# A change to a kernel

A Trainium2 kernel in raw Bass. Each change is traced through the code before it is run; then its result is given, and at the end why.

## The inputs

From the reference program:

~~~python
D_MODEL = 1024
BATCH = 1
SEQ = 256
DEPTH = 2
N_EVEN = (DEPTH + 1) // 2
N_ODD = DEPTH // 2
D_PLE = 256
D_FF = 2816
EPS = 1e-6
N_NORMS = 5
NEG_BIG = -1e30
F_MIN = 1e-6
LB_MAX = 0.999
A_HEADS = 8
A_HEAD_DIM = 64
A_WIDTH = A_HEADS * A_HEAD_DIM
A_CHUNK = 128
B_HEADS = 4
B_KEY_DIM = 128
B_VAL_DIM = 128
B_KW = B_HEADS * B_KEY_DIM
B_VW = B_HEADS * B_VAL_DIM
B_CHUNK = 64
EVEN_IN = 2 * A_WIDTH + 2 * B_KW + 2 * B_VW
EVEN_OUT = A_WIDTH + B_VW
C_HEADS = 8
C_NOPE = 128
C_ROPE = 64
C_V = 128
C_QK = C_NOPE + C_ROPE
Q_LORA = 384
KV_LORA = 256
ODD_IN = Q_LORA + KV_LORA + C_ROPE
ATTN_BLOCK = 128
ROPE_THETA = 10000.0
ATTN_SCALE = C_QK ** -0.5
DEPTH_2 = 1
ATTN_HEADS = 6
ATTN_HEAD_DIM = 64
ATTN_WIDTH = ATTN_HEADS * ATTN_HEAD_DIM
MOBA_BLOCK = 256
MOBA_TOPK = 3
MOBA_QUERY_CHUNK = 64
SSD_HEADS = 6
SSD_HEAD_DIM = 64
SSD_WIDTH = SSD_HEADS * SSD_HEAD_DIM
SSD_GROUPS = 2
SSD_STATE = 128
SSD_CONV = 4
SSD_CHUNK = 128
XBC_WIDTH = SSD_WIDTH + 2 * SSD_GROUPS * SSD_STATE
def setup_inputs(seed=0):
    out = dict(first_inputs(seed))
    for name, value in second_inputs(seed + 1).items():
        if name != "x":
            out[name + "_2"] = value
    return out
def setup_inputs(seed=0):
    import zlib
    import numpy as np
    out = dict(_drawn_inputs(seed))
    spreads = {}
    factors = {'gmlp_v_norm': 8.0,
     'gmlp_b_s': 8.0,
     'hgrn_out_norm': 8.0,
     'mla_q_a_norm': 8.0,
     'mla_kv_a_norm': 8.0,
     'mla_q_norm': 8.0,
     'mla_k_norm': 8.0,
     'conv_b_2': 7.12,
     'd_skip_2': 23.657,
     'ssd_norm_2': 15.111,
     'norm_ffn_2': 2.918,
     'norm_mix_2': 3.086,
     'dt_bias_2': 2.812,
     'a_log_2': 3.428,
     'pool_scale_2': 8.0}
    for name, (base, spread) in spreads.items():
        noise = np.random.default_rng([zlib.crc32(name.encode()), seed]).standard_normal(out[name].shape)
        drawn = base * np.exp(spread * noise) if base else spread * noise
        out[name] = __import__('jax').numpy.asarray(drawn.astype(out[name].dtype))
    for name, factor in factors.items():
        out[name] = (out[name] * factor).astype(out[name].dtype)
    return out
~~~

## The kernel

This version passes the check below. Parts that the changes do not touch are left out, as marked.

~~~python
import math
from contextlib import ExitStack
import concourse.bass as bass
from concourse import mybir
class Steps:
    def __init__(self, sem, names, calls=1):
        self.sem, self.names, self.calls, self.said = sem, names, calls, 0
    def after(self, name, call=0):
        return call * len(self.names) + self.names.index(name) + 1
    def done(self, instruction, name, call=0):
        self.said += 1
        assert self.said == self.after(name, call), (name, self.names[(self.said - 1) % len(self.names)])
        instruction.then_inc(self.sem, 1)
def build_block(nc, io, out):
    f32, f32r, i32 = mybir.dt.float32, mybir.dt.float32r, mybir.dt.int32
    ALU, ACT, AX = mybir.AluOpType, mybir.ActivationFunctionType, mybir.AxisListType
    P = 128
    T, D = io["x"].shape[1:]
    TT = T // P
    KT = D // P
    FF = io["ffn_w_gate"].shape[3]
    HC = 256
    NCH = FF // HC
    EPS = 1e-6
    assert T == 256 and D == 1024 and FF % HC == 0
    SLOT = 2048
    RING = 3
    FFN_SLOTS = 3 * NCH
# ... lines 29 to 31 left out
    for name in PLAN:
        base.append(total)
# ... lines 34 to 37 left out
    for name in PLAN:
        call_base.append([])
        bank_base.append([])
        for c, n in enumerate(FEATURES_OF[name]):
            call_base[-1].append(calls_so_far)
            bank_base[-1].append(banks_so_far)
# ... lines 44 to 48 left out
    with ExitStack() as stack:
        def sb(name, shape, dt=f32):
            return stack.enter_context(nc.sbuf_tensor(name, shape, dt))
        def sem(name):
            return stack.enter_context(nc.semaphore(name))
        SPARE = 10240
        SUM1, SUM2, SUM3, HIGH1, HIGH2, HIGH3 = (1536 + SLOT * i for i in range(6))
        MIX = 1536 + 6 * SLOT
# ... lines 57 to 62 stand in the diff
        x = sb("x_rows", [P, TT, D])
        xn = sb("xn", [P, TT, D])
# ... lines 65 to 68 left out
        prod_h = sb("prod_h", [P, 2, T], f32r)
        prod_l = sb("prod_l", [P, 2, T], f32r)
# ... lines 71 to 77 left out
        ones = sb("ones", [P, P])
        mean_sq = sb("mean_sq", [P, TT])
        rstd = sb("rstd", [P, TT])
        minus_half = sb("minus_half", [P, 16])
# ... lines 82 to 90 stand in the diff
        ssd_gain = sb("ssd_gain", [P, 384])
        pool_gain = sb("pool_gain", [P, 256])
# ... lines 93 to 102 left out
        arena = sb("arena", [P, 20552])
        ps = stack.enter_context(nc.psum_tensor("ps", [P, 8, 512], f32))
        def bank(b, w=512):
            return ps[:, b, 0:w]
# ... lines 107 to 112 left out
        weights_used = sem("weights_used")
# ... lines 114 to 120 left out
        cols_ready = sem("cols_ready")
# ... lines 122 to 134 left out
        prod_ready = sem("prod_ready")
        prod_turned = sem("prod_turned")
        blocks_ready = sem("blocks_ready")
        blocks_out = sem("blocks_out")
        blocks_moved = sem("blocks_moved")
        prod_high = sem("prod_high")
        prod_low = sem("prod_low")
# ... lines 142 to 144 left out
        sum_loaded = [sem(f"sum_loaded{j}") for j in range(2)]
        sum_ready, sum_high, sum_low = sem("sum_ready"), sem("sum_high"), sem("sum_low")
# ... lines 147 to 153 stand in the diff
            def __init__(self, s):
                self.sem, self.n = s, 0
# ... lines 156 to 159 left out
        act_link, dve_link, pool_link = Chain(act_chain), Chain(dve_chain), Chain(pool_chain)
# ... lines 161 to 171 left out
        for s, name in enumerate(PLAN):
# ... lines 173 to 175 left out
                    width[base[s] + j] = 3 * 384
            if name == "hybrid":
                for j in range(2):
# ... lines 179 to 194 stand in the diff
        summed = [base[s] + PLACE["sum", g] for s, name in enumerate(PLAN) if name == "ffn" for g in PAIRS]
        spare = {base[s] + u: u for s in range(1, len(PLAN)) if PLAN[s - 1] == "ple" for u in range(2)}
# ... lines 197 to 202 left out
        def split_high(act, n):
# ... lines 204 to 209 left out
            if n in summed:
                act.wait_ge(last_sum_ready, summed.index(n) + 1)
# ... lines 212 to 217 left out
        def split_low(dve, n):
            if n < 2:
                for j, (ready, done) in enumerate(((first_high, first_low), (high_ready, split_ready))):
                    dve.wait_ge(ready, n + 1)
                    nc.vector.tensor_tensor(first_part(wl, n, j), first_part(raw, n, j), first_part(wh, n, j).bitcast(f32),
                                            ALU.subtract).then_inc(done, 1)
                return
            dve.wait_ge(high_ready, n + 1)
            nc.vector.tensor_tensor(low_of(n)[:, 0:width[n]], raw[:, n % RING, 0:width[n]],
                                    high_of(n)[:, 0:width[n]].bitcast(f32), ALU.subtract)\
              .then_inc(split_ready, 1)
        class Ahead:
            def __init__(self, split):
                self.split, self.n = split, 0
            def through(self, eng, n):
                while self.n <= min(n, total - 1):
                    self.split(eng, self.n)
                    self.n += 1
            def before(self, eng, n):
                self.through(eng, n + RING - 1)
        act_ahead, dve_ahead = Ahead(split_high), Ahead(split_low)
# ... lines 239 to 263 left out
        def project_out(pe, s, c, n, by_halves=True, rest=None, order=(0, 1, 2, 3)):
            for j in range(4):
# ... lines 266 to 270 left out
                for i, (kk, half, tt) in enumerate(pieces):
# ... lines 272 to 276 left out
                    if j == 1 and i == 3 and rest is not None:
                        rest()
                m.then_inc(weights_used, 1)
        def load_square(sp, n, w, order=(0, 1, 2, 3)):
            v = w.rearrange("(k p) n -> p k n", p=P)
            for s, b in enumerate(order):
# ... lines 283 to 289 left out
        def rows_product(pe, n, outs, first_of=None, halfway=None, after_k=None):
            for half in range(2):
                take_slot(pe, n + half)
                for kk in range(4):
                    if first_of is not None and kk % 2 == 0:
# ... lines 295 to 298 left out
                    if after_k is not None:
                        after_k(4 * half + kk)
                if half == 0 and halfway is not None:
                    halfway()
        def columns_product(pe, n, outs, w, first_of=None, halfway=None):
            for half in range(2):
                take_slot(pe, n + half)
                for kk in range(4):
                    if first_of is not None and kk % 2 == 0:
                        turned_by(pe, first_of, 0, 2 * half + kk // 2 + 1)
                    for j, o in enumerate(outs):
                        m = by_columns(o, 4 * half + kk, n + half, kk, w, j * P, half + kk == 0, half + kk == 4)
                m.then_inc(weights_used, 1)
                if half == 0 and halfway is not None:
# ... lines 313 to 403 left out
        def half_tile_dve(dve, s, tt, u, gain):
# ... lines 405 to 408 left out
            for k in range(4 * u, 4 * u + 4):
                m = nc.vector.scalar_tensor_tensor(out=htl[:, k, tt * P:(tt + 1) * P], in0=ps[:, 2 * tt + u, (k % 4) * P:(k % 4 + 1) * P],
                                                   scalar=cols[:, gain + k:gain + k + 1], in1=hth[:, k, tt * P:(tt + 1) * P].bitcast(f32),
                                                   op0=ALU.mult, op1=ALU.subtract)
            m.then_inc(cols_low, 1)
        def norm_act(act, s, gain, banks=(0, 1, 2, 3)):
# ... lines 415 to 420 left out
            elif PLAN[s] == "hybrid":
# ... lines 422 to 424 left out
            elif gain is not None:
# ... lines 426 to 452 left out
        def norm_dve(dve, s, gain, banks=(0, 1, 2, 3)):
# ... lines 454 to 459 left out
            elif PLAN[s] == "hybrid":
# ... lines 461 to 477 left out
        def rms_row_pe(pe, r, b):
            pe.wait_ge(r_steps, 3 * r + 1)
            for tt in range(TT):
                m = nc.tensor.matmul(ps[:, b, tt * P:(tt + 1) * P], ones[:, :], r_diag[:, tt, :], start=True, stop=True)
# ... lines 482 to 500 left out
        def ffn_load(sp, n, f, w_gate, w_up, w_down):
# ... lines 502 to 507 left out
            def down(slot, k0):
                v = raw_view(slot, 2, D)
                return [(v[:, j:j + 1, :], d[:, k0 + j:k0 + j + 1, :]) for j in range(2)]
            def load_far(sp, q, c):
                if q > 0:
                    sp.wait_ge(sums_used, 3 * q)
                for half, at in ((0, SUM1), (1, SUM3)):
                    v = arena[:, at:at + SLOT].rearrange("p (k n) -> p k n", k=4)
# ... lines 516 to 518 left out
            for i, (kind, c) in enumerate(ORDER):
                j = n + i
                if kind in ("a", "b"):
                    pieces = gate_up(raw_view(j, 4, 2 * HC), "ab".index(kind), c * HC)
                elif kind == "d":
                    pieces = down(j, 2 * c)
                elif kind == "b11":
                    pieces = gate_up(raw_view(j, 4, 2 * HC), 0, c * HC)
                elif kind == "b21":
                    pieces = gate_up(raw_view(j, 4, 2 * HC), 1, c * HC)
                elif kind == "b22":
# ... lines 530 to 534 left out
                elif kind != "sum":
                    if j == 2:
                        sp.wait_ge(raw_loaded[0], 32)
                    load_slot(sp, j, pieces)
                for q, g in enumerate(PAIRS):
# ... lines 540 to 546 stand in the diff
            return (1, 2) if c - 2 in PAIRS else (0, 1)
        def far(c):
            return c - 1 in PAIRS
        def mixed(j):
            return arena[:, MIX + 512 * j:MIX + 512 * (j + 1)].rearrange("p (k t) -> p k t", k=4)
        near_1, far_1 = (xn[:, t, 512:1024] for t in range(2))
        far_0 = arena[:, FAR_ROWS:FAR_ROWS + 2 * HC]
        diag = arena[:, R_DIAG:R_DIAG + TT * P].rearrange("p (t n) -> p t n", t=TT)
        def product_rows(c, tt):
            if far(c):
                return (far_0, far_1)[tt]
            if c in PAIRS:
                return (bank(0), near_1)[tt]
            return bank(gate_banks(c)[tt])
        def row_scale(c, tt):
            return 1.0 if far(c) or (c in PAIRS and tt == 1) else rstd[:, tt:tt + 1]
# ... lines 563 to 569 stand in the diff
            def gate_up(place, k, banks=(0, 1)):
                m = by_rows([bank(b) for b in banks], k, place, k % 4, 2 * HC, k == 0, k == KT - 1)
                if k % 4 == 3:
                    m.then_inc(weights_used, 1)
            def down(c, halfway=None):
                first, last, place = c == 0, c == NCH - 1, n + PLACE["d", c]
                h, l = (last_h, last_l) if last else product_home(c)
                pe.wait_ge(prod_low, f * NCH + TURN.index(c) + 1)
                take_slot(pe, place)
                pieces = [(kk, tt, half) for kk in range(2) for tt in range(TT) for half in range(2)]
                if last:
                    pieces.sort(key=lambda v: (v[1], v[2]) if s == FINAL else v[2])
                for i, (kk, tt, half) in enumerate(pieces):
                    at = kk * D + half * 512
                    m = product(bank(4 + 2 * tt + half), h[:, tt, kk * P:(kk + 1) * P], l[:, tt, kk * P:(kk + 1) * P],
                                wh[:, place % RING, at:at + 512], wl[:, place % RING, at:at + 512],
                                first and kk == 0, last and kk == 1)
                    if last and s == FINAL and i in (3, 5):
                        m.then_inc(final_ready, 1)
                    elif last and i == 3:
                        m.then_inc(half_ready, 1)
                    if halfway is not None and i == 3:
                        halfway()
                m.then_inc(weights_used, 1)
            def turn_product(b=2):
                for tt in range(TT):
                    for kk in range(2):
                        at = tt * HC + kk * P
                        m = nc.tensor.transpose(ps[:, b, at:at + P], prod[:, tt, kk * P:(kk + 1) * P], ident[:, :])
                m.then_inc(prod_turned, 1)
# ... lines 600 to 603 left out
            def first_by_features(pe):
# ... lines 605 to 626 left out
                for b in range(4):
# ... lines 628 to 631 left out
                    elif b in (0, 2) or s == 0:
# ... lines 633 to 639 left out
            def first_by_tiles(pe):
                for tt in range(TT):
# ... lines 642 to 653 left out
                            m.then_inc(weights_used, 1)
                    if tt == 0:
# ... lines 656 to 673 stand in the diff
                    w = slice(kk * 512, (kk + 1) * 512)
                    m = product(bank(b), rows_h(kk), rows_l(kk), w_h[:, w], w_l[:, w], first and kk == 0, last and kk == 3, not first)
# ... lines 676 to 682 left out
            def of_slot(kind, c):
                p = n + PLACE[kind, c]
                take_slot(pe, p)
                return wh[:, p % RING, :], wl[:, p % RING, :]
            def of_sum(high, low):
                return arena_r[:, high:high + SLOT], arena_r[:, low:low + SLOT]
# ... lines 689 to 694 stand in the diff
                pe.wait_ge(prod_ready, f * NCH + TURN.index(c - 1) + 1)
                quarter(0, *near[0], *of_slot("b11", c), True, True).then_inc(weights_used, 1)
# ... lines 697 to 699 left out
                quarter(0, *near[1], *of_slot("b21", c), False, True).then_inc(weights_used, 1)
                pe.wait_ge(sum_low, 3 * q + 3)
# ... lines 702 to 732 stand in the diff
                if s + 1 in ple_of:
# ... lines 734 to 745 stand in the diff
                for tt in tiles or product_tiles(c):
                    if far(c):
                        act.wait_ge(combined, 5 * pair_of(c - 1) + (4, 3)[tt])
                    elif c in PAIRS:
                        act.wait_ge(prod_ready, f * NCH + TURN.index(c))
                        if tt == 1:
                            act.wait_ge(combined, 5 * pair_of(c) + 5)
                    else:
                        act.wait_ge(weights_used, n + PLACE["b", c] + 1)
                    nc.scalar.activation(silu_g[:, tt, :], product_rows(c, tt)[:, 0:HC], ACT.Silu, scale=row_scale(c, tt)).then_inc(silu_ready, 1)
# ... lines 756 to 780 stand in the diff
                act.wait_ge(mix_ready, f + 1)
                nc.scalar.activation(arena_r[:, MIX_HIGH:MIX_HIGH + 4 * 512], arena[:, MIX:MIX + 4 * 512], ACT.Copy)
                v = arena_r[:, MIX_HIGH + 4 * 512:MIX_HIGH + 5 * 512].rearrange("p (k t) -> p k t", k=4)
                nc.scalar.activation(v, rows_turned[:, 4:KT, P:T], ACT.Copy).then_inc(mix_high, 1)
            def sum_high_of(c, j, high, at):
                act.wait_ge(sum_ready, 3 * pair_of(c) + j)
                nc.scalar.activation(arena_r[:, high:high + SLOT], arena[:, at:at + SLOT], ACT.Copy).then_inc(sum_high, 1)
            def evict(c, j):
                if j == 0:
                    act.wait_ge(weights_used, n + PLACE["b11", c] + 1)
# ... lines 791 to 794 left out
            def through(kind, c):
                act_ahead.through(act, n + PLACE[kind, c])
# ... lines 797 to 803 left out
            if s == 0:
                act.wait_ge(cols_turned, 2)
                nc.scalar.activation(cols[:, MIX2:ROWS_A], ps[:, 5, MIX2:ROWS_A], ACT.Copy).then_inc(cols_ready, 1)
                nc.scalar.activation(conv_cols[:, :], ps[:, 5, P:P + ROWS_B], ACT.Copy).then_inc(cols_ready, 1)
# ... lines 808 to 874 stand in the diff
            def multiply(c):
                for i, tt in enumerate(product_tiles(c)):
                    dve.wait_ge(silu_ready, TT * (f * NCH + TURN.index(c)) + i + 1)
                    m = nc.vector.scalar_tensor_tensor(out=prod[:, tt, :], in0=product_rows(c, tt)[:, HC:2 * HC], scalar=row_scale(c, tt),
                                                       in1=silu_g[:, tt, :], op0=ALU.mult, op1=ALU.mult)
# ... lines 880 to 893 stand in the diff
                                        high[:, :, :].bitcast(f32), ALU.subtract).then_inc(prod_low, 1)
            def pair_of(c):
                return len(PAIRS) * f + PAIRS.index(c)
            def row_diagonals():
                rms(dve, s)
                for tt in range(TT):
                    m = nc.vector.tensor_scalar(diag[:, tt, :], ident[:, :], rstd[:, tt:tt + 1], None, ALU.mult)
                m.then_inc(mix_diag, 1)
            def turned_rows():
                dve_link(dve, nc.vector.tensor_tensor(rows_turned, hth[:, :, :].bitcast(f32), htl[:, :, :].bitcast(f32), ALU.add))
# ... lines 904 to 910 stand in the diff
                dve_link(dve, nc.vector.tensor_tensor(mixed(1), mixed(0), a11, ALU.subtract))
                nc.vector.tensor_tensor(mixed(3), mixed(1), a12, ALU.add).then_inc(mix_ready, 1)
            def mix_low_parts():
                dve.wait_ge(mix_high, f + 1)
                nc.vector.tensor_tensor(arena_r[:, MIX:MIX + 4 * 512], arena[:, MIX:MIX + 4 * 512],
                                        arena_r[:, MIX_HIGH:MIX_HIGH + 4 * 512].bitcast(f32), ALU.subtract)
                at = MIX_HIGH + 4 * 512
                nc.vector.tensor_tensor(arena_r[:, MIX + 4 * 512:MIX + 5 * 512].rearrange("p (k t) -> p k t", k=4), rows_turned[:, 4:KT, P:T],
                                        arena_r[:, at:at + 512].bitcast(f32).rearrange("p (k t) -> p k t", k=4), ALU.subtract).then_inc(mix_low, 1)
            def raw_of(kind, c):
                p = n + PLACE[kind, c]
                dve.wait_ge(raw_loaded[p % RING], 32 * loads_through(p))
                return raw[:, p % RING, :]
            def sum_of(at):
                return arena[:, at:at + SLOT]
            def far_sum(c):
                q = pair_of(c)
                for loaded in sum_loaded:
                    dve.wait_ge(loaded, 32 * (q + 1))
                nc.vector.tensor_tensor(sum_of(SUM3), sum_of(SUM3), sum_of(SUM1), ALU.add).then_inc(sum_ready, 1)
            def near_sums(c):
                q = pair_of(c)
                w = raw_of("b11", c)
                dve.wait_ge(sum_ready, 3 * q + 1)
                dve.wait_ge(mix_low, f + 1)
                nc.vector.tensor_tensor(sum_of(SUM1), sum_of(SUM1), w, ALU.add).then_inc(sum_ready, 1)
                nc.vector.tensor_tensor(sum_of(SUM2), sum_of(SUM3), w, ALU.add).then_inc(sum_ready, 1)
            def last_sum(c):
                p = n + PLACE["sum", c]
                dve.wait_ge(split_ready, p - RING + 1)
                dve.wait_ge(sum_ready, 3 * pair_of(c) + 3)
                nc.vector.tensor_tensor(raw[:, p % RING, :], sum_of(SUM2), raw_of("b21", c), ALU.add).then_inc(last_sum_ready, 1)
            def sum_low_of(c, j, high, at):
                dve.wait_ge(sum_high, 3 * pair_of(c) + j)
                if j == 1:
                    dve.wait_ge(sum_ready, 3 * pair_of(c) + 3)
                if j == 3:
                    dve.wait_ge(last_sum_ready, pair_of(c) + 1)
                nc.vector.tensor_tensor(arena_r[:, at:at + SLOT], arena[:, at:at + SLOT], arena_r[:, high:high + SLOT].bitcast(f32),
                                        ALU.subtract).then_inc(sum_low, 1)
            def combine(c, j):
                q = 5 * pair_of(c)
                if j == 0:
                    dve.wait_ge(evicted, 2 * pair_of(c) + 2)
                    m = nc.vector.tensor_tensor(far_1, far_1, bank(3), ALU.subtract)
                elif j == 1:
                    dve.wait_ge(sums_used, 3 * pair_of(c) + 3)
                    m = nc.vector.tensor_tensor(near_1, near_1, bank(1), ALU.add)
                elif j == 2:
                    dve.wait_ge(combined, q + 2)
                    m = nc.vector.tensor_tensor(far_1, far_1, near_1, ALU.subtract)
                elif j == 3:
                    dve.wait_ge(weights_used, n + PLACE["b22", c] + 1)
                    m = nc.vector.tensor_tensor(far_0, bank(2), near_1, ALU.subtract)
                else:
                    dve.wait_ge(weights_used, n + PLACE["sum", c] + 1)
                    m = nc.vector.tensor_tensor(near_1, near_1, bank(3), ALU.add)
                m.then_inc(combined, 1)
            def through(kind, c):
                dve_ahead.through(dve, n + PLACE[kind, c])
# ... lines 971 to 976 left out
            if s == 0:
                dve.wait_ge(cols_ready, 3)
                nc.vector.tensor_tensor(lb[:, 0, :], cols[:, LB:LB + 4], cols[:, LB:LB + 4], ALU.subtract).then_inc(lb_steps, 1)
            multiply(0)
            row_diagonals()
            if s == 0:
                dve.wait_ge(lb_steps, 2)
                dve_link(dve, nc.vector.reciprocal(lb[:, 2, :], lb[:, 1, :]))
                dve_link(dve, nc.vector.tensor_tensor(lb[:, 2, :], lb[:, 2, :], lb[:, 1, :], ALU.mult))
# ... lines 986 to 1007 stand in the diff
                    combine(c, 2)
                    combine(c, 3)
                    multiply(c + 1)
# ... lines 1011 to 1053 stand in the diff
                turn_dve(dve, s + 1, 0, 2, dst=p_low, dst_h=p_high, banks=(3,))
            if s != FINAL:
                add_result(dve, s, 0.5 if f < 4 else 1.0)
        rows_turned = arena[:, SUM2:SUM2 + KT * T].rearrange("p (k t) -> p k t", k=KT)
# ... lines 1058 to 1060 left out
        last_h, last_l = hth[:, KT - 2:KT, :], htl[:, KT - 2:KT, :]
# ... lines 1062 to 1068 left out
        final_sq = arena[:, 1536:1536 + TT * D].rearrange("p (t n) -> p t n", t=TT)
        last_sq = arena[:, 4096:4097]
# ... lines 1071 to 1077 left out
        p_rows = arena[:, 0:TT * HC].rearrange("p (t n) -> p t n", t=TT)
        ple_sq = arena[:, 1536:1536 + TT * D].rearrange("p (t n) -> p t n", t=TT)
        gained = arena[:, 5120:5120 + TT * D].rearrange("p (t n) -> p t n", t=TT)
        ple_ms = arena[:, 4096:4096 + 2 * TT]
        ple_warm = arena[:, 4104:4105]
        ple_rs = arena[:, 4100:4100 + TT]
        gain_row = arena[:, 512:512 + D]
# ... lines 1085 to 1095 left out
        def ple_pe(pe, s, l):
# ... lines 1097 to 1101 left out
            for tt in range(TT):
                for kk in range(2):
                    for half in range(2):
                        c = kk * D + half * 512
                        m = product(bank(2 * tt + half), p_high[:, kk, tt * P:(tt + 1) * P], p_low[:, kk, tt * P:(tt + 1) * P],
# ... lines 1107 to 1123 left out
            for tt in range(TT):
                for j in (2, 3):
# ... lines 1126 to 1129 left out
                    for i, (kk, half) in enumerate(pieces):
# ... lines 1131 to 1145 left out
        def ple_act(act, s, l):
# ... lines 1147 to 1151 left out
            nc.scalar.activation(ple_warm, ones[:, 0:1], ACT.Sigmoid)
# ... lines 1153 to 1239 left out
        def repeated(v, axis, n):
            v = v.unsqueeze(axis)
            return v.broadcast_to([n if i == axis else d for i, d in enumerate(v.shape)])
# ... lines 1243 to 2435 left out
        def hybrid_act(act, s):
# ... lines 2437 to 2486 left out
            def row_high(j):
                act.wait_ge(HA_PE.sem, HA_PE.after(f"rows_turned{j}"))
# ... lines 2489 to 2529 left out
        def hybrid_dve(dve, s):
# ... lines 2531 to 2629 left out
            def low(k, n_k, src):
                return nc.vector.tensor_tensor(htl[:, k:k + n_k, :].rearrange("p k t -> p (k t)"), src,
                                               hth[:, k:k + n_k, :].bitcast(f32).rearrange("p k t -> p (k t)"), ALU.subtract)
# ... lines 2633 to 2712 left out
        def load_rows(q, which):
            for dst, at, v in which:
                q.dma_start(dst[at:at + v.shape[0], :], v).then_inc(gains_rows_loaded if v is PARAM_ROWS[0][2] else rows_loaded, 16)
# ... lines 2716 to 2742 left out
        def final_act(act):
            for tt, o, at, name in ((0, slice(0, D), mean_sq[:, 0:1], "0"), (1, slice(0, HD), mean_sq[:, 1:2], "1a"),
                                    (1, slice(HD, D), last_sq, "1b")):
                act.wait_ge(FIN_DVE.sem, FIN_DVE.after("sum" + name))
# ... lines 2747 to 2784 left out
        def _(pool):
# ... lines 2786 to 2792 left out
            nc.gpsimd.memset(ones[:, :], 1.0).then_inc(consts_ready, 1)
# ... lines 2794 to 2807 left out
        def _(act):
            load_rows(act, PARAM_ROWS)
            act.wait_ge(cols_turned, 1)
            nc.scalar.activation(cols[:, 0:MIX2], ps[:, 7, 0:MIX2], ACT.Copy).then_inc(cols_ready, 1)
            act.wait_ge(cols_ready, 1)
# ... lines 2813 to 2829 left out
        def _(dve):
            dve.wait_ge(cols_ready, 1)
# ... lines 2832 to 2883 left out
~~~

## The check

Each version is built for the chip and then run in the instruction-level simulator with its race detector on. The run must end, and the outputs must be finite and agree with the reference within bounds. A version can fail by a data race, a semaphore race, a deadlock, NaN or inf, wrong values, a read of memory that it has not written, or a refusal by the build. The simulator fills memory that was never written with NaN and refuses most reads of bytes that still belong to an earlier tile.

## Change 1, to the kernel above

~~~diff
--- before.py
+++ after.py
@@ -57,6 +57,7 @@
         MIX_HIGH = MIX + 5 * 4 * P
         FAR_ROWS = MIX_HIGH + 5 * 4 * P
         R_DIAG = FAR_ROWS + 2 * HC
+        MOVED = R_DIAG + TT * P
         raw = sb("raw", [P, RING, SLOT])
         wh = sb("wh", [P, RING, SLOT], f32r)
         wl = sb("wl", [P, RING, SLOT], f32r)
@@ -82,9 +83,8 @@
         p_high = sb("p_high", [P, 2, T], f32r)
         p_low = sb("p_low", [P, 2, T], f32r)
         prod_blocks = xn[:, 0, 0:512]
-        bounce = nc.dram_tensor("bounce", [P, 512], f32).ap()
+        bounce = [nc.dram_tensor(f"bounce{j}", [P, 512], f32).ap() for j in range(2)]
         prod_moved = xn[:, 1, 0:512]
-        moved_tiles = prod_moved.rearrange("p (q g t) -> p g q t", q=4, g=4)
         vnorm = sb("vnorm", [P, 512])
         onorm = sb("onorm", [P, 128])
         qk_norm = sb("qk_norm", [P, 2, 64])
@@ -147,7 +147,7 @@
         last_sum_ready = sem("last_sum_ready")
         sums_used = sem("sums_used")
         mix_diag, mix_row, mix_ready = sem("mix_diag"), sem("mix_row"), sem("mix_ready")
-        mix_high, mix_low = sem("mix_high"), sem("mix_low")
+        mix_taken, mix_high, mix_low = sem("mix_taken"), sem("mix_high"), sem("mix_low")
         evicted, combined = sem("evicted"), sem("combined")
         act_chain, dve_chain, pool_chain = sem("act_chain"), sem("dve_chain"), sem("pool_chain")
         class Chain:
@@ -179,16 +179,18 @@
                     width[base[s] + 2 + j] = 4 * 384
                     width[base[s] + 4 + j] = 4 * 262
         PAIRS = (3, 7)
-        ORDER = [("a", 0), ("b", 0), ("a", 1), ("b", 1), ("d", 0)]
-        waiting, c = [1], 2
-        while c < NCH - 1:
+        ORDER, waiting, c = [], [], 0
+        while c < NCH:
             if c in PAIRS:
                 ORDER += [("b11", c), ("b21", c), ("b22", c), ("d", waiting.pop(0)), ("sum", c)]
-                waiting, c = [c + 1, c], c + 2
+                waiting, c = waiting + [c + 1, c], c + 2
             else:
-                ORDER += [("a", c), ("b", c)] + [("d", w) for w in waiting]
-                waiting, c = [c], c + 1
-        ORDER += [("a", c), ("b", c)] + [("d", w) for w in waiting] + [("d", c)]
+                ORDER += [("a", c), ("b", c)]
+                if len(waiting) > 1:
+                    ORDER.append(("d", waiting.pop(0)))
+                waiting, c = waiting + [c], c + 1
+        LAST_DOWN = [ORDER[-1][1]] + waiting
+        ORDER += [("d", w) for w in waiting]
         assert len(ORDER) == FFN_SLOTS
         PLACE = {what: i for i, what in enumerate(ORDER)}
         TURN = [c for kind, c in ORDER if kind == "d"]
@@ -540,7 +542,9 @@
                     if i == PAIR_LOADS[g]:
                         sp.wait_ge(weights_used, n + 2)
                         load_far(sp, len(PAIRS) * f + q, g)
-        PAIR_LOADS = {g: (7 if q == 0 else PLACE["d", PAIRS[0]]) for q, g in enumerate(PAIRS)}
+        PAIR_LOADS = {g: max(6, PLACE["a", g - 1]) for g in PAIRS}
+        def early_low(c, k):
+            return TURN.index(c) - 2 > TURN.index(k) + 1
         def gate_banks(c):
             if c == 1:
                 return (2, 3)
@@ -563,7 +567,11 @@
         def product_tiles(c):
             return (1, 0) if far(c) else (0, 1)
         def product_home(c):
-            return (p_high, p_low) if far(c) else (prod_h, prod_l)
+            return (p_high, p_low) if TURN.index(c) % 2 else (prod_h, prod_l)
+        def moved_home(c):
+            return arena[:, MOVED:MOVED + 512] if TURN.index(c) % 2 else prod_moved
+        def moved_tiles(c):
+            return moved_home(c).rearrange("p (q g t) -> p g q t", q=4, g=4)
         def prod_tiles(v):
             return v[:, :, :].rearrange("p t (k q m) -> p (t k) q m", k=2, q=4)
         def ffn_pe(pe, n, s, f):
@@ -656,18 +664,20 @@
                         turn_tile(pe, s, 1, 0)
                         turn_tile(pe, s, 1, 1)
             def plain(c, between=None):
+                if c - 2 in PAIRS:
+                    pe.wait_ge(combined, 5 * (len(PAIRS) * f + PAIRS.index(c - 2)) + 4)
+                elif c > 1:
+                    pe.wait_ge(prod_ready, f * NCH + TURN.index(0 if c == 2 else c - 1) + 1)
                 for half, kind in enumerate("ab"):
                     take_slot(pe, n + PLACE[kind, c])
                     for kk in range(4):
                         gate_up(n + PLACE[kind, c], 4 * half + kk, gate_banks(c))
                     if half == 0 and between is not None:
                         between()
-            def turn_first():
-                pe.wait_ge(prod_ready, f * NCH + 1)
-                turn_product(0)
+            def spread_rstd():
                 pe.wait_ge(mix_diag, f + 1)
                 for tt in range(TT):
-                    m = nc.tensor.matmul(ps[:, 1, tt * P:(tt + 1) * P], ones[:, :], diag[:, tt, :], start=True, stop=True)
+                    m = nc.tensor.matmul(ps[:, 7, tt * P:(tt + 1) * P], ones[:, :], diag[:, tt, :], start=True, stop=True)
                 m.then_inc(mix_row, 1)
             def quarter(b, rows_h, rows_l, w_h, w_l, first, last):
                 for kk in range(4):
@@ -689,6 +699,7 @@
             def pair(c):
                 q = len(PAIRS) * f + PAIRS.index(c)
                 near = [of_tile(v, 0, 0) for v in (hth, htl)], [of_tile(v, 0, 1) for v in (hth, htl)]
+                pe.wait_ge(prod_ready, f * NCH + TURN.index(c - 1))
                 pe.wait_ge(mix_low, f + 1)
                 pe.wait_ge(sum_low, 3 * q + 1)
                 quarter(3, *of_mix(2), *of_sum(HIGH3, SUM3), True, True).then_inc(sums_used, 1)
@@ -702,31 +713,27 @@
                 quarter(1, *of_mix(1), *of_sum(HIGH2, SUM2), True, True).then_inc(sums_used, 1)
                 pe.wait_ge(evicted, 2 * q + 2)
                 quarter(2, *of_mix(3), *of_slot("b22", c), False, True).then_inc(weights_used, 1)
-                down(c - 1)
+                down(ORDER[PLACE["b22", c] + 1][1])
                 pe.wait_ge(combined, 5 * q + 1)
                 quarter(3, *of_mix(4), *of_slot("sum", c), False, True).then_inc(weights_used, 1)
-                pe.wait_ge(combined, 5 * q + 4)
             if after_ple(s):
                 first_by_tiles(pe)
             else:
                 first_by_features(pe)
-            plain(1, turn_first)
-            if s == 0:
-                pe.wait_ge(cols_ready, 3)
-            down(0)
-            pe.wait_ge(prod_ready, f * NCH + 2)
-            pe.wait_ge(mix_ready, f + 1)
-            waiting, c = [1], 2
+            plain(1, spread_rstd)
+            c = 2
             while c < NCH - 1:
                 if c in PAIRS:
                     pair(c)
-                    waiting, c = [c + 1, c], c + 2
+                    c += 2
                 else:
                     plain(c)
-                    for w in waiting:
-                        down(w)
-                    pe.wait_ge(prod_ready, f * NCH + TURN.index(c) + 1)
-                    waiting, c = [c], c + 1
+                    if c == 2:
+                        pe.wait_ge(mix_taken, f + 1)
+                        if s == 0:
+                            pe.wait_ge(cols_ready, 3)
+                    down(ORDER[PLACE["b", c] + 1][1])
+                    c += 1
             def turn_last():
                 pe.wait_ge(prod_ready, (f + 1) * NCH)
                 turn_product()
@@ -734,12 +741,10 @@
                     pe.wait_ge(p_loaded, 16 * (ple_of[s + 1] + 1))
                     turn_bank(0, 2, p_rows, 3)
             plain(NCH - 1)
-            if len(waiting) == 1:
-                down(waiting[0], turn_last)
-            else:
-                down(waiting[0])
-                turn_last()
-                down(waiting[1])
+            for w in LAST_DOWN[:-2]:
+                down(w)
+            turn_last()
+            down(LAST_DOWN[-2])
             down(NCH - 1)
         def ffn_act(act, n, s, f):
             def silu(c, tiles=None):
@@ -756,25 +761,25 @@
             def pair_of(c):
                 return len(PAIRS) * f + PAIRS.index(c)
             def moves(c):
-                return f * (NCH - 2) + TURN.index(c)
+                return f * (NCH - 1) + TURN.index(c) + 1
             def move_out(c):
                 act.wait_ge(blocks_ready, moves(c))
-                act.dma_start(bounce, prod_blocks).then_inc(blocks_out, 16)
+                act.dma_start(bounce[TURN.index(c) % 2], prod_blocks).then_inc(blocks_out, 16)
             def move_in(c):
                 act.wait_ge(blocks_out, 16 * moves(c))
                 if TURN.index(c) > 1:
-                    act.wait_ge(prod_low, f * NCH + TURN.index(c))
-                act.dma_start(prod_moved.rearrange("p (q c) -> p q c", q=4),
-                              bounce.rearrange("(q n) (r c) -> (n r) q c", q=4, r=4)).then_inc(blocks_moved, 16)
+                    act.wait_ge(prod_low, f * NCH + TURN.index(c) - 1)
+                act.dma_start(moved_home(c).rearrange("p (q c) -> p q c", q=4),
+                              bounce[TURN.index(c) % 2].rearrange("(q n) (r c) -> (n r) q c", q=4, r=4)).then_inc(blocks_moved, 16)
             def moved(c):
                 act.wait_ge(blocks_moved, 16 * moves(c))
             def high(c):
                 moved(c)
-                if not far(c) and PLACE["d", c] > 4:
-                    act.wait_ge(weights_used, n + max(PLACE["d", w] for w in TURN[:TURN.index(c)] if not far(w)) + 1)
-                nc.scalar.activation(prod_tiles(product_home(c)[0]), moved_tiles, ACT.Copy).then_inc(prod_high, 1)
+                if TURN.index(c) > 1:
+                    act.wait_ge(weights_used, n + PLACE["d", TURN[TURN.index(c) - 2]] + 1)
+                nc.scalar.activation(prod_tiles(product_home(c)[0]), moved_tiles(c), ACT.Copy).then_inc(prod_high, 1)
             def high_turned(i, b, to):
-                act.wait_ge(prod_turned, 2 * f + i)
+                act.wait_ge(prod_turned, f + i)
                 nc.scalar.activation(to[:, :, :], bank(b).rearrange("p (t k) -> p t k", t=TT), ACT.Copy)\
                   .then_inc(prod_high, 1)
             def mix_high_parts():
@@ -808,67 +813,66 @@
                 act.wait_ge(lb_steps, 1)
                 nc.scalar.activation(lb[:, 1, :], lb[:, 0, :], ACT.Exp).then_inc(lb_steps, 1)
             rms(act, s)
+            def next_of(c):
+                return TURN[TURN.index(c) + 1]
             silu(0)
-            through("d", 0)
-            high_turned(1, 0, prod_h)
+            act_ahead.through(act, n + 4)
+            move_out(0)
             act_ahead.through(act, n + 5)
+            move_in(0)
             silu(1)
+            high(0)
             act_ahead.through(act, n + 6)
             move_out(1)
+            move_in(1)
             mix_high_parts()
-            move_in(1)
-            act_ahead.through(act, n + 7)
-            high(1)
-            late, c = None, 2
+            c = 2
             while c < NCH - 1:
                 if c in PAIRS:
+                    k = ORDER[PLACE["b22", c] + 1][1]
                     evict(c, 0)
-                    high(c - 1)
-                    through("d", c - 1)
+                    high(next_of(k))
+                    through("d", k)
                     evict(c, 1)
                     through("sum", c)
                     silu(c + 1)
                     act_ahead.through(act, n + PLACE["sum", c] + 1)
                     move_out(c + 1)
-                    silu(c, (0,))
+                    silu(c)
                     move_in(c + 1)
                     act_ahead.through(act, n + PLACE["sum", c] + 2)
-                    silu(c, (1,))
+                    move_out(c)
                     act_ahead.through(act, n + PLACE["sum", c] + 3)
-                    high(c + 1)
-                    move_out(c)
-                    act_ahead.through(act, n + PLACE["sum", c] + 4)
+                    if early_low(c, k):
+                        high(TURN[TURN.index(c) - 2])
                     move_in(c)
-                    late, c = c, c + 2
+                    c += 2
                     continue
-                pair_next = c + 1 in PAIRS
-                if pair_next:
+                k = ORDER[PLACE["b", c] + 1][1]
+                if c + 1 in PAIRS:
                     sum_high_of(c + 1, 1, HIGH3, SUM3)
-                    through("b11", c + 1)
+                act_ahead.through(act, n + PLACE["a", c] + 3)
+                if c + 1 in PAIRS:
                     sum_high_of(c + 1, 2, HIGH1, SUM1)
                     sum_high_of(c + 1, 3, HIGH2, SUM2)
-                elif late is None:
-                    through("a", c + 1)
+                high(next_of(k))
                 silu(c)
-                if late is not None:
-                    high(late)
-                    through("a", c + 1)
-                    late = None
-                through(*(("b21", c + 1) if pair_next else ("b", c + 1)))
+                act_ahead.through(act, n + PLACE["b", c] + 3)
                 move_out(c)
-                if pair_next:
-                    through("b22", c + 1)
+                act_ahead.through(act, n + PLACE["d", k] + 3)
                 move_in(c)
-                if not pair_next:
-                    through("d", c)
-                    high(c)
                 c += 1
+            act_ahead.through(act, n + PLACE["a", c] + 3)
+            if len(LAST_DOWN) < 5:
+                high(LAST_DOWN[1])
             silu(c)
-            if late is not None:
-                high(late)
+            for k, after in zip(LAST_DOWN, LAST_DOWN[2:-1]):
+                act_ahead.through(act, n + PLACE["d", k] + 2)
+                high(after)
             act_ahead.through(act, n + FFN_SLOTS)
-            high_turned(2, 2, last_h)
+            high_turned(1, 2, last_h)
             if s + 1 in ple_of:
+                act.wait_ge(prod_low, f * NCH + NCH - 2)
                 turn_act(act, s + 1, 0, 2, dst=p_high, banks=(3,))
             act_ahead.before(act, n + FFN_SLOTS - 1)
         def ffn_dve(dve, n, s, f):
@@ -880,14 +884,14 @@
                 m.then_inc(prod_ready, 1)
             def turn_blocks(c):
                 dve.wait_ge(prod_ready, f * NCH + TURN.index(c) + 1)
-                if TURN.index(c) > 1:
-                    dve.wait_ge(blocks_out, 16 * (f * (NCH - 2) + TURN.index(c) - 1))
+                if TURN.index(c) > 0:
+                    dve.wait_ge(blocks_out, 16 * (f * (NCH - 1) + TURN.index(c)))
                 nc.vector.transpose(prod_blocks.rearrange("p (r g t) -> p g r t", r=4, g=4),
                                     prod[:, :, :].rearrange("p t (k n r) -> p (t k) r n", k=2, r=4)).then_inc(blocks_ready, 1)
             def low(c):
                 h, l = product_home(c)
                 dve.wait_ge(prod_high, f * NCH + TURN.index(c) + 1)
-                nc.vector.tensor_tensor(prod_tiles(l), moved_tiles, prod_tiles(h).bitcast(f32), ALU.subtract).then_inc(prod_low, 1)
+                nc.vector.tensor_tensor(prod_tiles(l), moved_tiles(c), prod_tiles(h).bitcast(f32), ALU.subtract).then_inc(prod_low, 1)
             def low_turned(c, b, to, high):
                 dve.wait_ge(prod_high, c + (f * NCH + 1))
                 nc.vector.tensor_tensor(to[:, :, :], bank(b).rearrange("p (t k) -> p t k", t=TT),
@@ -904,7 +908,10 @@
             def mix_rows():
                 v = rows_turned
                 dve.wait_ge(mix_row, f + 1)
-                dve_link(dve, nc.vector.tensor_tensor(v, v, repeated(bank(1, T), 1, KT), ALU.mult))
+                nc.vector.tensor_tensor(v, v, repeated(bank(7, T), 1, KT), ALU.mult).then_inc(mix_taken, 1)
+            def mix():
+                v = rows_turned
+                dve.wait_ge(mix_taken, f + 1)
                 a11, a12, a21, a22 = (v[:, 4 * half:4 * half + 4, tt * P:(tt + 1) * P] for tt in range(TT) for half in range(2))
                 nc.vector.tensor_tensor(mixed(2), a11, a21, ALU.subtract)
                 dve_link(dve, nc.vector.tensor_tensor(mixed(0), a21, a22, ALU.subtract))
@@ -986,22 +993,25 @@
                 dve_link(dve, nc.vector.tensor_tensor(lb[:, 0, :], lb[:, 2, :], lb[:, 2, :], ALU.subtract))
                 dve_link(dve, nc.vector.tensor_scalar(lb[:, 0, :], lb[:, 0, :], 0.0, 0.999, ALU.max, ALU.min))
                 dve_link(dve, nc.vector.tensor_scalar(lb[:, 1, :], lb[:, 0, :], -1.0, 1.0, ALU.mult, ALU.add))
+            def next_of(c):
+                return TURN[TURN.index(c) + 1]
+            turn_blocks(0)
             dve_ahead.through(dve, n + 4)
             turned_rows()
-            low_turned(0, 0, prod_l, prod_h)
+            mix_rows()
             dve_ahead.through(dve, n + 5)
-            mix_rows()
+            mix()
             multiply(1)
             turn_blocks(1)
-            far_sum(PAIRS[0])
+            low(0)
             dve_ahead.through(dve, n + 6)
             mix_low_parts()
-            dve_ahead.through(dve, n + 7)
-            low(1)
-            late, c = None, 2
+            c = 2
             while c < NCH - 1:
                 if c in PAIRS:
-                    through("d", c - 1)
+                    k = ORDER[PLACE["b22", c] + 1][1]
+                    low(next_of(k))
+                    through("d", k)
                     combine(c, 0)
                     through("sum", c)
                     combine(c, 1)
@@ -1011,43 +1021,39 @@
                     turn_blocks(c + 1)
                     dve_ahead.through(dve, n + PLACE["sum", c] + 1)
                     combine(c, 4)
-                    dve_ahead.through(dve, n + PLACE["sum", c] + 2)
                     multiply(c)
                     turn_blocks(c)
-                    low(c + 1)
-                    dve_ahead.through(dve, n + PLACE["sum", c] + 4)
-                    late, c = c, c + 2
+                    dve_ahead.through(dve, n + PLACE["sum", c] + 3)
+                    if early_low(c, k):
+                        low(TURN[TURN.index(c) - 2])
+                    c += 2
                     continue
-                pair_next = c + 1 in PAIRS
-                if pair_next:
-                    if c + 1 != PAIRS[0]:
-                        far_sum(c + 1)
+                k = ORDER[PLACE["b", c] + 1][1]
+                if c + 1 in PAIRS:
+                    far_sum(c + 1)
                     near_sums(c + 1)
-                    sum_low_of(c + 1, 1, HIGH3, SUM3)
-                    through("b11", c + 1)
-                elif late is None:
-                    through("a", c + 1)
+                else:
+                    dve_ahead.through(dve, n + PLACE["a", c] + 3)
+                low(next_of(k))
                 multiply(c)
                 turn_blocks(c)
-                if late is not None:
-                    low(late)
-                    through("a", c + 1)
-                    late = None
-                if pair_next:
+                if c + 1 in PAIRS:
+                    sum_low_of(c + 1, 1, HIGH3, SUM3)
+                    dve_ahead.through(dve, n + PLACE["a", c] + 3)
                     sum_low_of(c + 1, 2, HIGH1, SUM1)
-                    through("b21", c + 1)
+                dve_ahead.through(dve, n + PLACE["b", c] + 3)
+                if c + 1 in PAIRS:
                     last_sum(c + 1)
                     sum_low_of(c + 1, 3, HIGH2, SUM2)
-                    through("b22", c + 1)
-                    low(c)
-                else:
-                    through("b", c + 1)
-                    through("d", c)
-                    low(c)
+                dve_ahead.through(dve, n + PLACE["d", k] + 3)
                 c += 1
+            dve_ahead.through(dve, n + PLACE["a", c] + 3)
+            if len(LAST_DOWN) < 5:
+                low(LAST_DOWN[1])
             multiply(NCH - 1)
-            if late is not None:
-                low(late)
+            for k, after in zip(LAST_DOWN, LAST_DOWN[2:-1]):
+                dve_ahead.through(dve, n + PLACE["d", k] + 2)
+                low(after)
             dve_ahead.through(dve, n + FFN_SLOTS)
             low_turned(NCH - 1, 2, last_l, last_h)
             if s + 1 in ple_of:
~~~

### Trace

1. Hunks in order.
- MOVED is a new arena region after R_DIAG.
- `bounce` becomes two DRAM tensors. `mix_taken` is a new semaphore.
- ORDER, LAST_DOWN, PLACE and TURN are rebuilt, delaying most down products.
- PAIR_LOADS and `early_low` choose far-load and early-split points.
- `product_home` and `moved_home` alternate by TURN parity.
- PE: `plain` gains waits at its start, `turn_first` becomes `spread_rstd` on bank 7, `pair` takes its down from ORDER, and the tail runs over LAST_DOWN.
- ACT: the count in `moves`, the waits in `move_in` and `high`, and the whole loop change.
- DVE: `turn_blocks`, `low`, the `mix_rows`/`mix` split, and the loop change.

2. Order by hand. NCH = 2816/256 = 11. Places are:
- a0 0, b0 1, a1 2, b1 3, a2 4, b2 5, d0 6
- b11(3) 7, b21 8, b22 9, d1 10, sum3 11
- a5 12, b5 13, d2 14, a6 15, b6 16, d4 17
- b11(7) 18, b21 19, b22 20, d3 21, sum7 22
- a9 23, b9 24, d5 25, a10 26, b10 27, d6 28
- d8 29, d7 30, d9 31, d10 32

That is 33 entries, equal to FFN_SLOTS. TURN = 0,1,2,4,3,5,6,8,7,9,10 and LAST_DOWN = [6,8,7,9,10]. TURN equals the order in which products are made, so the `prod_ready` numbering holds.

3. Space. MIX = 1536 + 12288 = 13824, MIX_HIGH 16384, FAR_ROWS 18944, R_DIAG 19456, MOVED 19712. The end is 20224, below the arena's 20552. The neighbouring `diag` ends at 19712. Users of that range in other stages are left out.

4. Does bank 7 collide? `spread_rstd` waits for `mix_diag`, which DVE raises after `cols_ready` 3 when s == 0. The ACT read of bank 7 for `cols` therefore precedes it. DVE reads the bank in `mix_rows` and raises `mix_taken`; PE waits for that before `down(0)`, the first printed down product into bank 7. No overlap there.

5. Gate banks. `plain(2)` writes banks 0 and 1 after `prod_ready` 1. `pair(3)` writes bank 3 after `prod_ready` 2, when chunk 1 is consumed. `plain(5)` uses banks 1 and 2 after `combined` 4, and combine 3 was the last reader of bank 2. `plain(6)` waits for `prod_ready` 6, which covers bank 0 of chunk 3 and bank 1 of chunk 5. The second pair repeats this. `turn_last` uses bank 2 after all eleven products.

6. `silu_g` is single. Could silu(1) overwrite it under multiply(0)? ACT runs `move_out(0)` first, waiting for `blocks_ready`, which DVE raises only after waiting for `prod_ready`. Later silus follow the previous chunk's `move_out` likewise.

7. Outward moves. `turn_blocks` runs for ten chunks per ffn, so `f * (NCH - 1) + TURN.index(c) + 1` counts correctly. Each `move_out` is followed by a `move_in` that waits for `blocks_out` before the next `move_out`. Only one outward DMA is in flight. `bounce[idx % 2]` is rewritten after `high` waited for the inward move of idx-2 in the first trips: move_out(3), idx 4, follows high(2).

8. Inward moves share one semaphore, `blocks_moved`. Can two be in flight while a wait names the first? With f = 0 the ACT order is: move_in(0), high(0), move_in(1), high(1), move_in(2), high(2). In those trips `moved(c)` stands between successive moves, so each target belongs to one DMA.

At c = 3, k = 1. ACT runs high(2), silu(4), move_out(4), silu(3), move_in(4), splits to 13, move_out(3), splits to 14, then the test on `early_low(3, 1)`: 4 - 2 > 1 + 1 is 2 > 2, false. Then move_in(3).

9. Does anything before move_in(3) show that move_in(4) has landed? It waits for `blocks_out` 16 * 5, an outward count. It also waits for `prod_low` >= 4 - 1 = 3, the low parts of chunks 0, 1 and 2. The second does not depend on move_in(4). `turn_blocks(3)` on DVE waits for `prod_ready` 5 and `blocks_out` 64. The weight splits depend on loads and `weights_used`, not on this move. So no wait for `blocks_moved` stands between the two moves.

10. At c = 5, ACT reaches `high(next_of(2))` = high(4), which waits for `blocks_moved` >= 16 * 4 = 64. Three moves gave 48. The missing 16 must come from move_in(4), and move_in(3) raises the same semaphore. The DMA page of the Trainium skill says completion is not FIFO per issuing engine and asks for one semaphore per in-flight slot, because a later DMA's increments can fill an earlier one's count. If move_in(3) could raise the count first, the wait could pass while `moved_home(4)`, the arena region, is incomplete. The old code had `high(c + 1)` between these moves; the new order removes that wait. The printed code otherwise separates overlapping loads: `raw_loaded[p % RING]` and two `sum_loaded`.

11. The order recurs: move_in(5) is issued before high(3), waiting for `blocks_out` 96 and `prod_low` 4, that is low(4).

12. High and low lists to the end. ACT does high for 0, 1, 2 (pair 3), 4 (c = 5), 3 (c = 6), 5 (pair 7). Then `early_low(7, 3)` is 8 - 2 > 4 + 1, true, so high(6). At c = 9, k = 5 and `next_of(5)` = 6, so high(6) runs again. `len(LAST_DOWN) < 5` is false with five entries. The zip pairs 6 with 7 and 8 with 9, giving high(7) and high(9). Chunk 8 is never taken. DVE's `low` follows the same list.

13. The counts still total ten, so no hang follows from this. The second high(6) reads `prod_moved` (index 6, even) after move_in(7) (index 8, even) was issued into the same bytes. Of the inward moves it waits only for `moved(6)`, so the DMA write and this read are unordered: a data race. Apart from races, `down(8)` would take `p_high` still holding chunk 5's parts, giving wrong sums.

14. Slots. DVE has split slot 8 before last_sum(3) writes slot 11 in `raw[2]`; near_sums(3) reads slot 7 before its own split frees it. Split 10 needs `weights_used` 8, met by b11. The far load at i = 15 waits for `sums_used` 3, met in pair 3. No waiting cycle appears in these trips.

15. Weighing. Three faults stand, the first of them only likely: the shared `blocks_moved` target at high(4), the unordered reuse of `prod_moved` at the second high(6), and chunk 8's missing split. The first is met in chunk order at c = 5 of the first ffn, well before c = 9. It would race if different DMAs' increments could meet that wait. A semaphore race is the forecast; if the detector were to take same-queue DMAs as ordered, the data race at c = 9 would follow.

Verdict before the run: it fails with a semaphore race (chance of passing: 3 in 100).

### Result

The version failed with a data race.

~~~text
RaceCondition: Single-core race (core 0)
READ(xn) without proper synchronization with prior op WRITE(xn) that updates blocks_moved to 144, but this READ only waited on blocks_moved >= 128. The prior op is SDMA packets on HWDGE queue of Activation (qActDynamicHW) engines 0,1,2,3,4,5,6,7,8,9,10,11,12,13,14,15 (#28 on engine 0).
Prior Instruction I-1300 : ACT DMACopy wait:S[prod_low]>=7 out=[dt.float32@xn_set+1024:[[2048, 128], [128, 4], [1, 128]]] in=[dt.float32@bounce0_set:[[128, 128], [16384, 4], [1, 128]]] queue=qActDynamicHW mode=Copy oob_is_err=True cce_op=AluOpType.bypass single_packet=False ant_dge_precooked=True  update:S[blocks_moved]+=16
Current Instruction I-1306 : ACT Activation wait:S[weights_used]>=22 out=[dt.float32r@prod_h_set:[[512, 128], [1, 512]]] in=[dt.float32@xn_set+1024:[[2048, 128], [32, 4], [128, 4], [1, 32]], 0, 1, 0] func=ActivationFunctionType.Copy  update:S[prod_high]++1
~~~

## Trying a fix

Step 13 found it: `move_in(7)` is the write raising `blocks_moved` to 144 (16 * 9, `prod_low` >= 7), and the repeated high(6) at c = 9 is the `prod_h` Activation (`weights_used` >= 22). The split list must skip the chunk taken early, on ACT and DVE.

~~~diff
--- before.py
+++ after.py
@@ -546,4 +546,7 @@
         def early_low(c, k):
             return TURN.index(c) - 2 > TURN.index(k) + 1
+        def next_split(c, k):
+            ahead = any(early_low(g, ORDER[PLACE["b22", g] + 1][1]) for g in PAIRS if g < c)
+            return TURN[TURN.index(k) + 1 + int(ahead)]
         def gate_banks(c):
             if c == 1:
@@ -765,4 +768,6 @@
             def move_out(c):
                 act.wait_ge(blocks_ready, moves(c))
+                if TURN.index(c) > 1:
+                    moved(TURN[TURN.index(c) - 2])
                 act.dma_start(bounce[TURN.index(c) % 2], prod_blocks).then_inc(blocks_out, 16)
             def move_in(c):
@@ -856,5 +861,5 @@
                     sum_high_of(c + 1, 2, HIGH1, SUM1)
                     sum_high_of(c + 1, 3, HIGH2, SUM2)
-                high(next_of(k))
+                high(next_split(c, k))
                 silu(c)
                 act_ahead.through(act, n + PLACE["b", c] + 3)
@@ -873,5 +878,5 @@
             high_turned(1, 2, last_h)
             if s + 1 in ple_of:
-                act.wait_ge(prod_low, f * NCH + NCH - 2)
+                act.wait_ge(weights_used, n + PLACE["d", LAST_DOWN[-2]] + 1)
                 turn_act(act, s + 1, 0, 2, dst=p_high, banks=(3,))
             act_ahead.before(act, n + FFN_SLOTS - 1)
@@ -1035,5 +1040,5 @@
                 else:
                     dve_ahead.through(dve, n + PLACE["a", c] + 3)
-                low(next_of(k))
+                low(next_split(c, k))
                 multiply(c)
                 turn_blocks(c)
~~~

Chunk 8 is now split at c = 9, before `move_in(9)`; its wait for `down(5)` needs only slots already split. `move_out` now waits for the old reader of its bounce tensor. The turn into `p_high` before a ple stage waits for `down(9)`, which reads `p_high`. Counts stay at ten, so no deadlock is expected. A risk is other stages' use of MOVED. Chance of passing: 60 in 100.

The patched version passed the check.

The run confirms that the three mends together pass; it was not run on a chip. The helper `next_split` cures the reported fault. No run tested the added waits in `move_out` or before the turn into `p_high` alone. At `move_out(7)` the one in `move_out` waits for `blocks_moved` 112, the count of `move_in(6)`. Given up: `silu(9)` now stands behind `high(8)`, which waits for `down(5)`.

## Why change 1 failed

The rule comes from the code: an engine's read of a buffer must be finished before a DMA that writes it is issued, or come after a wait or an explicit drain that shows that DMA landed, such as a wait for its full count; the DMA page of the Trainium skill agrees on the full count. Before the change, each chunk was split once, before the next inward move into `prod_moved`. A chip would be harmed: `down(6)` may multiply chunk 7's data, and `down(8)` takes chunk 5's parts.

The trace in hindsight. Steps 12 and 13 found the reported pair. Step 15 ranked it second, with "A semaphore race is the forecast". It left out what the wait for `blocks_out` 80 before `move_in(3)` shows of `move_in(4)`. An increment that is ordered after the counted ones does not make a `wait_ge` race, and the run passed the `high(4)` wait of step 10 without a report: `move_out(3)`, whose full count ACT waits for before `move_in(3)`, is queued behind `move_in(4)`, and by the DMA page each SDMA engine's increment lands after its earlier writes.

The printed code did show that the second `high(6)` lacks any wait for the move into its bytes, whatever order the queue keeps; that certain fault deserved the higher rank.

Step 15 also counts too few faults. Before a ple stage the change let ACT turn the next input into `p_high` after `prod_low` had counted nine chunks. `low(9)` and `down(9)`, which read `p_high`, come later, and no printed wait holds the write behind them (`turn_act` is left out).

Step 10 used only half of the DMA page, which gives no completion order per issuing engine but lets each SDMA engine's increment land only after its earlier writes. The patched version keeps this order: `move_in(3)` is issued before `high(4)` waits for 64. Its pass settles nothing about the chip.

To carry over. When a schedule is generated from a list such as TURN, write out every consumer call for the chosen constants and check that each index occurs exactly once, before the next write to its buffer. Rank an access with no sufficient wait above a shared DMA count where the later move is issued only after a wait that shows the earlier one landed.
